# Issue and completion tracking of the expert-gate scatters on the GpSimd queue, with their pacing

A Trainium2 kernel in raw Bass, reviewed for correctness before it was run.

## The reference

~~~python
import math
import jax, jax.numpy as jnp
from jax import lax
import numpy as np
D_MODEL = 1024
BATCH = 1
SEQ = 512
DEPTH = 1
CHUNK = 64
Q_BLOCK = 128
FOX_HEADS = 8
FOX_HEAD_DIM = 64
FOX_WIDTH = FOX_HEADS * FOX_HEAD_DIM
GLA_HEADS = 4
GLA_KEY_DIM = 128
GLA_VAL_DIM = 256
GLA_QK_WIDTH = GLA_HEADS * GLA_KEY_DIM
GLA_V_WIDTH = GLA_HEADS * GLA_VAL_DIM
GLA_GATE_RANK = 16
GLA_GATE_TEMP = 16.0
GLA_NORM_EPS = 1e-5
PEER_HEADS = 8
PEER_N_KEYS = 128
PEER_N_EXPERTS = PEER_N_KEYS * PEER_N_KEYS
PEER_QUERY_DIM = 256
PEER_HALF = PEER_QUERY_DIM // 2
PEER_TOPK = 16
PEER_TOKEN_BLOCK = 128
ALPHA = (2.0 * DEPTH) ** 0.25
BETA = (8.0 * DEPTH) ** -0.25
LN_EPS = 1e-5
IN_SPLIT_SIZES = (FOX_WIDTH, FOX_WIDTH, FOX_WIDTH, FOX_HEADS,
                  GLA_QK_WIDTH, GLA_QK_WIDTH, GLA_V_WIDTH, GLA_V_WIDTH, GLA_GATE_RANK,
                  D_MODEL, D_MODEL)
IN_WIDTH = sum(IN_SPLIT_SIZES)
IN_SPLIT_POINTS = tuple(int(v) for v in np.cumsum(IN_SPLIT_SIZES)[:-1])
kernel_name = "hybrid_fox_gla_peer_block"
def layer_norm(x, gain, bias):
    xf = x.astype(jnp.float32)
    mu = jnp.mean(xf, axis=-1, keepdims=True)
    var = jnp.mean(jnp.square(xf - mu), axis=-1, keepdims=True)
    y = (xf - mu) * lax.rsqrt(var + LN_EPS)
    return (y * gain.astype(jnp.float32) + bias.astype(jnp.float32)).astype(x.dtype)
def fox_attention(q, k, v, f_logit):
    B, S, H, dh = q.shape
    log_f = jax.nn.log_sigmoid(f_logit.astype(jnp.float32))
    c = jnp.cumsum(log_f, axis=1).transpose(0, 2, 1)
    scale = dh ** -0.5
    outs = []
    for i in range(S // Q_BLOCK):
        q0, q1 = i * Q_BLOCK, (i + 1) * Q_BLOCK
        qb, kb, vb = q[:, q0:q1], k[:, :q1], v[:, :q1]
        logits = jnp.einsum('bqhd,bkhd->bhqk', qb, kb).astype(jnp.float32) * scale
        logits = logits + c[:, :, q0:q1, None] - c[:, :, None, :q1]
        q_pos = jnp.arange(q0, q1)[:, None]
        k_pos = jnp.arange(q1)[None, :]
        logits = jnp.where(k_pos <= q_pos, logits, -jnp.inf)
        probs = jax.nn.softmax(logits, axis=-1).astype(v.dtype)
        outs.append(jnp.einsum('bhqk,bkhd->bqhd', probs, vb))
    return jnp.concatenate(outs, axis=1)
def gla_chunk_attention(q, k, v, log_a):
    B, S, H, dk = q.shape
    dv = v.shape[-1]
    nc = S // CHUNK
    def to_chunks(t):
        return t.reshape(B, nc, CHUNK, *t.shape[2:]).swapaxes(0, 1)
    la = to_chunks(log_a)
    cum = jnp.cumsum(la, axis=2)
    total = cum[:, :, -1]
    k_dec = to_chunks(k).astype(jnp.float32) * jnp.exp(total[:, :, None] - cum)
    qc = to_chunks(q).astype(jnp.float32)
    vc = to_chunks(v).astype(jnp.float32)
    def step(state, inp):
        q_c, k_c, v_c, tot = inp
        state = state * jnp.exp(tot)[..., None] + jnp.einsum('bchk,bchv->bhkv', k_c, v_c)
        o_c = jnp.einsum('bchk,bhkv->bchv', q_c, state)
        return state, o_c
    init = jnp.zeros((B, H, dk, dv), jnp.float32)
    _, o = lax.scan(step, init, (qc, k_dec, vc, total))
    return o.swapaxes(0, 1).reshape(B, S, H, dv)
def peer_layer(h, w_query, sub_keys, expert_u, expert_v):
    B, S, D = h.shape
    T = B * S
    ht = h.reshape(T, D)
    q = jnp.einsum('td,dhq->thq', ht, w_query).reshape(T, PEER_HEADS, 2, PEER_HALF)
    scores = jnp.einsum('thpc,hpnc->thpn', q, sub_keys).astype(jnp.float32)
    s_top, i_top = lax.top_k(scores, PEER_TOPK)
    cand = (s_top[:, :, 0, :, None] + s_top[:, :, 1, None, :]).reshape(T, PEER_HEADS, PEER_TOPK * PEER_TOPK)
    cand_idx = (i_top[:, :, 0, :, None] * PEER_N_KEYS + i_top[:, :, 1, None, :]).reshape(T, PEER_HEADS, PEER_TOPK * PEER_TOPK)
    best, pos = lax.top_k(cand, PEER_TOPK)
    expert_idx = jnp.take_along_axis(cand_idx, pos, axis=-1)
    gates = jax.nn.softmax(best, axis=-1).astype(h.dtype)
    nb = T // PEER_TOKEN_BLOCK
    hb = ht.reshape(nb, PEER_TOKEN_BLOCK, D)
    ib = expert_idx.reshape(nb, PEER_TOKEN_BLOCK, PEER_HEADS * PEER_TOPK)
    gb = gates.reshape(nb, PEER_TOKEN_BLOCK, PEER_HEADS * PEER_TOPK)
    def block(args):
        h_blk, i_blk, g_blk = args
        u = expert_u[i_blk]
        vv = expert_v[i_blk]
        act = jax.nn.gelu(jnp.einsum('td,tkd->tk', h_blk, u), approximate=False)
        return jnp.einsum('tk,tkd->td', act * g_blk, vv)
    out = lax.map(block, (hb, ib, gb))
    return out.reshape(B, S, D)
def setup_inputs(seed: int = 0) -> dict:
    key = jax.random.key(seed)
    ks = jax.random.split(key, 17)
    f32 = jnp.float32
    nrm = lambda k, shape: jax.random.normal(k, shape, f32)
    L = DEPTH
    return {
        "x": nrm(ks[0], (BATCH, SEQ, D_MODEL)),
        "w_in": nrm(ks[1], (L, D_MODEL, IN_WIDTH)) * D_MODEL ** -0.5,
        "fox_f_bias": 3.0 + 0.5 * nrm(ks[2], (L, FOX_HEADS)),
        "gla_gate_up": nrm(ks[3], (L, GLA_GATE_RANK, GLA_QK_WIDTH)) * GLA_GATE_RANK ** -0.5,
        "gla_gate_bias": 0.1 * nrm(ks[4], (L, GLA_QK_WIDTH)),
        "gla_norm_gain": 1.0 + 0.02 * nrm(ks[5], (L, GLA_HEADS, GLA_VAL_DIM)),
        "w_out_fox": nrm(ks[6], (L, FOX_WIDTH, D_MODEL)) * FOX_WIDTH ** -0.5,
        "w_out_gla": nrm(ks[7], (L, GLA_V_WIDTH, D_MODEL)) * GLA_V_WIDTH ** -0.5,
        "w_out": nrm(ks[8], (L, D_MODEL, D_MODEL)) * (D_MODEL ** -0.5 * BETA),
        "ln1_gain": 1.0 + 0.02 * nrm(ks[9], (L, D_MODEL)),
        "ln1_bias": 0.02 * nrm(ks[10], (L, D_MODEL)),
        "peer_w_query": nrm(ks[11], (L, D_MODEL, PEER_HEADS, PEER_QUERY_DIM)) * D_MODEL ** -0.5,
        "peer_sub_keys": nrm(ks[12], (L, PEER_HEADS, 2, PEER_N_KEYS, PEER_HALF)) * PEER_HALF ** -0.5,
        "peer_expert_u": nrm(ks[13], (L, PEER_N_EXPERTS, D_MODEL)) * D_MODEL ** -0.5,
        "peer_expert_v": nrm(ks[14], (L, PEER_N_EXPERTS, D_MODEL)) * BETA,
        "ln2_gain": 1.0 + 0.02 * nrm(ks[15], (L, D_MODEL)),
        "ln2_bias": 0.02 * nrm(ks[16], (L, D_MODEL)),
    }
def reference(x, w_in, fox_f_bias, gla_gate_up, gla_gate_bias, gla_norm_gain, w_out_fox, w_out_gla,
              w_out, ln1_gain, ln1_bias, peer_w_query, peer_sub_keys, peer_expert_u, peer_expert_v,
              ln2_gain, ln2_bias):
    B, S, D = x.shape
    for l in range(DEPTH):
        proj = jnp.einsum('bsd,de->bse', x, w_in[l])
        (fq, fk, fv, ff, gq, gk, gv, gg, glr, mga, mgb) = jnp.split(proj, IN_SPLIT_POINTS, axis=-1)
        y_fox = fox_attention(fq.reshape(B, S, FOX_HEADS, FOX_HEAD_DIM),
                              fk.reshape(B, S, FOX_HEADS, FOX_HEAD_DIM),
                              fv.reshape(B, S, FOX_HEADS, FOX_HEAD_DIM),
                              ff + fox_f_bias[l])
        y_fox = jnp.einsum('bsf,fd->bsd', y_fox.reshape(B, S, FOX_WIDTH), w_out_fox[l])
        log_a = jax.nn.log_sigmoid((glr @ gla_gate_up[l] + gla_gate_bias[l]).astype(jnp.float32)) / GLA_GATE_TEMP
        o = gla_chunk_attention((gq * GLA_KEY_DIM ** -0.5).reshape(B, S, GLA_HEADS, GLA_KEY_DIM),
                                gk.reshape(B, S, GLA_HEADS, GLA_KEY_DIM),
                                gv.reshape(B, S, GLA_HEADS, GLA_VAL_DIM),
                                log_a.reshape(B, S, GLA_HEADS, GLA_KEY_DIM))
        o = o * lax.rsqrt(jnp.mean(jnp.square(o), axis=-1, keepdims=True) + GLA_NORM_EPS) * gla_norm_gain[l].astype(jnp.float32)
        o = o.reshape(B, S, GLA_V_WIDTH).astype(x.dtype) * jax.nn.silu(gg)
        y_gla = jnp.einsum('bsv,vd->bsd', o, w_out_gla[l])
        merged = jax.nn.sigmoid(mga) * y_fox + jax.nn.sigmoid(mgb) * y_gla
        mix = jnp.einsum('bsd,de->bse', merged, w_out[l])
        x = layer_norm(ALPHA * x + mix, ln1_gain[l], ln1_bias[l])
        ffn = peer_layer(x, peer_w_query[l], peer_sub_keys[l], peer_expert_u[l], peer_expert_v[l])
        x = layer_norm(ALPHA * x + ffn, ln2_gain[l], ln2_bias[l])
    return x
_drawn_inputs = setup_inputs
def setup_inputs(seed=0):
    import zlib
    import numpy as np
    out = dict(_drawn_inputs(seed))
    spreads = {}
    factors = {'gla_norm_gain': 3.729, 'ln2_gain': 2.862, 'ln2_bias': 2.858}
    for name, (base, spread) in spreads.items():
        noise = np.random.default_rng([zlib.crc32(name.encode()), seed]).standard_normal(out[name].shape)
        drawn = base * np.exp(spread * noise) if base else spread * noise
        out[name] = __import__('jax').numpy.asarray(drawn.astype(out[name].dtype))
    for name, factor in factors.items():
        out[name] = (out[name] * factor).astype(out[name].dtype)
    return out
~~~

## The kernel before

This version passed the check below.

Parts that the change does not touch are left out, as marked.

~~~python
from contextlib import ExitStack
import concourse.bass as bass
from concourse import mybir
ALU = mybir.AluOpType
ACT = mybir.ActivationFunctionType
AX = mybir.AxisListType
F32 = mybir.dt.float32
F32R = mybir.dt.float32r
BF16 = mybir.dt.bfloat16
U32 = mybir.dt.uint32
P = 128
D = 1024
S = 512
KC = D // P
TB = S // P
CHUNK = 64
NCH = S // CHUNK
FH, FD = 8, 64
GH, GK, GV = 4, 128, 256
GRANK = 16
SMALL = 32 + GRANK
GATE_TEMP = 16.0
PH = 8
NKEY = 128
TOPK = 16
HP = 2 * PH
ALPHA = 2.0 ** 0.25
EPS = 1e-5
NEG = -1e30
NEG_REPLACE = -3.0e38
QW = 1024
RING = 8
STAGE = 4
UNIT = 4
NUNIT = NKEY // UNIT
KIB = 1024
NPICK = PH * TOPK
ND = S - P
DENSE = TB - 1
HEAD_PICKS = TOPK
FILLS = 32
FIRST_FILL = 10
WT = 6
UNITS_HELD = 3
GATHER = 8
TILE_US = 5.44
Q_LATE = 4
Q_SOON = 3
POOL_TILES = 14
FIRST_BEST_US = 11.5
EXP_AT = {6: 0, 19: 1, 33: 2, 48: 3}
Q_SLOTS = 8
SC_SLOTS = 4
WIDE, NARROW = 4, 4
NCAND = WIDE * TOPK + (TOPK - WIDE) * NARROW
CHUNK_PICKS = 8
FIRST_PICK = 6
LAST_PICK = 122
LN_FIRST = 123
TAIL_TILES = 5
WARM = 3
FIRST_BESIDE, BESIDE, FIRST_SCATTER = 10, 2, 14
EARLY_CELLS, PAIR_CELLS, LATE_CELLS = 155, 216, 13
PAIR_FIRST, PAIRS = 56, 32
PAIR_END = PAIR_FIRST + 2 * PAIRS
COMBINE_AT = PAIR_FIRST - 4
HALF = S // 2
HK = KC // 2
def picks_by(v):
    return max(0, min(NPICK, (v - FIRST_PICK + 1) * NPICK // (LAST_PICK - FIRST_PICK + 1)))
def tile_due(cell):
    first = BESIDE * (POOL_TILES - FIRST_BESIDE)
    if cell < EARLY_CELLS:
        return FIRST_SCATTER + max(0, cell - first) * (PAIR_FIRST - FIRST_SCATTER) // (EARLY_CELLS - first)
    return PAIR_END + (cell - EARLY_CELLS - PAIR_CELLS) * 3 // LATE_CELLS
def product_due(cell):
    return (cell - EARLY_CELLS) * 7 * PAIRS // PAIR_CELLS + 1
def product_at(q, part):
    if part <= 1:
        return part if q == 0 else 7 * q - 1 + part
    order = 7 * q + (3, 2, 4, 5).index(part) + 2 if part < 6 else 7 * q + 8
    return order - 2 if part == 6 and q == PAIRS - 1 else order
def on_vector(tile):
    return tile >= POOL_TILES
def build(nc, xT, x, mix_stream, fox_stream, small_w, fox_f_bias, gate_up, gate_bias, gla_gain,
          ln1_gain, ln1_bias, ln2_gain, ln2_bias, keysT, expert_uT, expert_v, out):
    gate_dram = nc.dram_tensor("gate_scratch", [NKEY, P, ND], F32, kind="Internal").ap()
    act_dram = nc.dram_tensor("activation_scratch", [NKEY, P, S], F32, kind="Internal").ap()
    with ExitStack() as ctx:
        origin = (nc.sbuf_base + 127) // 128 * 128
        ctx.enter_context(nc.sbuf_tensor("arena", [P, (411 * KIB // 2 + 128) // 4], F32))
        def at(name, shape, dt, kib):
            return nc.alloc_sbuf_tensor_at(name, shape, dt, offset=origin + int(kib * KIB))
        stage = at("stage", [P, STAGE, QW], F32, 0)
        w_hi = at("w_hi", [P, RING, QW], F32R, 16)
        w_lo = at("w_lo", [P, RING, QW], F32R, 48)
        x_hi = at("x_hi", [P, KC, S], F32R, 80)
        x_lo = at("x_lo", [P, KC, S], F32R, 96)
        Q = 112
        small_sb = at("small_sb", [P, KC, SMALL], F32, Q + 0)
        glrT = at("glrT", [GRANK + 1, S], F32, Q + 1.5)
        gate_up_sb = at("gate_up_sb", [GRANK + 1, GH * GK], F32, Q + 3.5)
        later_r = at("later_r", [P, P], F32R, Q + 5.5)
        glr_parts = at("glr_parts", [P, S], F32R, Q + 12)
        up_parts = at("up_parts", [P, GH * GK], F32R, Q + 14)
# ... lines 106 to 140 left out
        cand = at("cand", [P, PH, TOPK * TOPK], F32, Q + 68)
        scat_idx = at("scat_idx", [P, DENSE, NPICK], U32, Q + 76)
        scat_gate = at("scat_gate", [P, DENSE, NPICK], F32, Q + 77.5)
        gat = at("gat", [P, GATHER, D], F32, 80)
        mix_hi = [at(f"mix_hi{j}", [P, HK, HALF], F32R, Q + 20 + 8 * j) for j in range(4)]
# ... lines 146 to 155 left out
        E = Q + 80
# ... lines 157 to 177 left out
        ijg = at("ijg", [P, 2, 3, P], F32, E + 7)
        raw_gate = at("raw_gate", [P, NPICK], F32, E + 3)
        cell_no = at("cell_no", [P, NPICK], F32, E + 3.5)
        aidx = at("aidx", [P, NPICK], U32, E + 10)
        zeros = at("zeros", [P, P], F32, E + 13)
        spare = at("spare", [P, P], F32, E + 10.5)
        eidx = at("eidx", [P, NPICK], U32, E + 0.5)
        weight = at("weight", [P, NPICK], F32, E + 1)
        act_out = [at("act_out_a", [P, S], F32, Q + 56), at("act_out_b", [P, S], F32, Q + 58)]
        stats = tiny[:, 0:48]
# ... lines 188 to 197 left out
        f_bias = tiny[0:FH, 224:225]
        g0 = tiny[:, 64:64 + NPICK]
        token = tiny[:, 226:227]
        gsum = tiny[:, 232:240]
        grec = tiny[:, 240:248]
        bank = [ctx.enter_context(nc.psum_tensor(f"bank{i}", [P, 512], F32)) for i in range(8)]
# ... lines 204 to 206 left out
        def sem(name):
            return ctx.enter_context(nc.semaphore(name))
        landed = [sem(f"landed{i}") for i in range(STAGE)]
        hi_done, split_done, quarter_used = sem("hi_done"), sem("split_done"), sem("quarter_used")
        const_made, pool_step = sem("const_made"), sem("pool_step")
        xt_in = [sem(f"xt_in{i}") for i in range(5)]
        small_in, gate_up_in, bias_in, gla_gain_in, gain_in = sem("small_in"), sem("gate_up_in"), sem("bias_in"), sem("gla_gain_in"), sem("gain_in")
        xt_hi, xt_split = sem("xt_hi"), sem("xt_split")
        sel_made, sel_ready = sem("sel_made"), sem("sel_ready")
        small_done, glr_ready, ff_ready, cum_ready = sem("small_done"), sem("glr_ready"), sem("ff_ready"), sem("cum_ready")
        aux_done, proj_evac = sem("aux_done"), sem("proj_evac")
        la_ready, kdec_ready = sem("la_ready"), sem("kdec_ready")
        warm_made = sem("warm_made")
        ind_made, tot_turned, etot_ready = sem("ind_made"), sem("tot_turned"), sem("etot_ready")
        z_parts, later_ready, la_hi_done, la_split = sem("z_parts"), sem("later_ready"), sem("la_hi_done"), sem("la_split")
        fill_done, fill_evac = sem("fill_done"), sem("fill_evac")
        fox_logits, fox_max, fox_exp, fox_norm = sem("fox_logits"), sem("fox_max"), sem("fox_exp"), sem("fox_norm")
        fox_turned, fox_pT, fox_pv, fox_hi, fox_split = sem("fox_turned"), sem("fox_pT"), sem("fox_pv"), sem("fox_hi"), sem("fox_split")
        kv_done, state_done, o_read, o_evac = sem("kv_done"), sem("state_done"), sem("o_read"), sem("o_evac")
        rms_sqrt, silu_ready, o_gated = sem("rms_sqrt"), sem("silu_ready"), sem("o_gated")
        wout_done = sem("wout_done")
        oT_done, oT_hi, oT_split = sem("oT_done"), sem("oT_hi"), sem("oT_split")
        sig_ready, merged, m_hi_done, m_split = sem("sig_ready"), sem("merged"), sem("m_hi_done"), sem("m_split")
        x_in, ln_var, ln_sqrt, x1_ready, acc_ready = sem("x_in"), sem("ln_var"), sem("ln_sqrt"), sem("x1_ready"), sem("acc_ready")
        x1T_done, x1T_hi, x1T_split = sem("x1T_done"), sem("x1T_hi"), sem("x1T_split")
        q_evac, keys_in = sem("q_evac"), sem("keys_in")
        q_part, q_tokens, q_turned = sem("q_part"), sem("q_tokens"), sem("q_turned")
        sc_done, sc_evac, first_done = sem("sc_done"), sem("sc_evac"), sem("first_done")
        best_ready, gate_exp, eidx_ready = sem("best_ready"), sem("gate_exp"), sem("eidx_ready")
        zeros_made, zero_filled, scat_ready = sem("zeros_made"), sem("zero_filled"), sem("scat_ready")
        scattered = [sem(f"scattered{b}") for b in range(DENSE)]
        gathered = [sem(f"gathered{i}") for i in range(GATHER)]
        act_got = [sem(f"act_got{i}") for i in range(NPICK // CHUNK_PICKS)]
        picked, value_split = sem("picked"), sem("value_split")
        act_written = [sem("act_written_a"), sem("act_written_b")]
        gates_in = [sem(f"gates_in{i}") for i in range(UNITS_HELD)]
        act_in = [sem(f"act_in{i}") for i in range(UNITS_HELD)]
        gelu_done, wt_mul, wt_hi_done, wt_done = sem("gelu_done"), sem("wt_mul"), sem("wt_hi_done"), sem("wt_done")
        ffn_done = sem("ffn_done")
        ln2_in, ln2_var, ln2_sqrt, y_ready, y_out = sem("ln2_in"), sem("ln2_var"), sem("ln2_sqrt"), sem("y_ready"), sem("y_out")
        act_step, dve_step = sem("act_step"), sem("dve_step")
        mix_made, mix_rounded, mix_split = sem("mix_made"), sem("mix_rounded"), sem("mix_split")
        sum_made, part_hi, part_done = sem("sum_made"), sem("part_hi"), sem("part_done")
        prod_done, kept_done, joined = sem("prod_done"), sem("kept_done"), sem("joined")
        n_proj = 9 * 4
        first_merge = n_proj
        first_wout = first_merge + 4 * KC
        first_query = first_wout + 8
        first_expert = first_query + HP
        first_value = first_expert + NKEY
        HEADS = [(0, h) for h in range(4)]
        for b in range(DENSE):
            for h in range(4):
                HEADS += [(b, h + 4)] + [(b + 1, h)] * (b + 1 < DENSE)
        CELLS = [(b, h, k) for b, h in HEADS for k in range(h * HEAD_PICKS, (h + 1) * HEAD_PICKS)]
        X_PIECES = [0, 1, 2, 4, 6, 8]
        PT_UNITS = ["fq", "fk", "z", "fv", "sfx", "tot"]
        AUX = ["z", "sfx", "tot"]
        FILL = [("gk", r) for r in range(TB)] + [("gq", r) for r in range(TB)]
        FILL += [(name, r) for name in ("gv0", "gv1", "gg0", "gg1") for r in range(TB)]
        FILL_LAG = 2
        STREAMED = ["fq", "fk", "fv", "gk", "gq", "gv0", "gv1", "gg0", "gg1"]
        first_fill = 4 * STREAMED.index("gk")
        def fill_quarters_used(halves):
            used = 0
            for h in range(halves):
                name, r = FILL[h // 2]
                if name == "gq":
                    used += h % 2
                elif r == TB - 1:
                    used += 2
            return used
        def wait_fill(eng, p):
            name, r = FILL[p]
            if name == "gq":
                eng.wait_ge(quarter_used, first_fill + 4 + r + 1)
            elif r == TB - 1:
                eng.wait_ge(quarter_used, 4 * STREAMED.index(name) + 4)
            else:
                eng.wait_ge(fill_done, sum(q != "gq" and rr < TB - 1 for q, rr in FILL[:p + 1]))
        def fox_at(i):
            c, j = divmod(i, 2 * TB)
            return 2 * c + j % 2, j // 2
        q_bank = [bank[c] for c in range(Q_LATE)] + [bank[4 + c % 2] for c in range(Q_LATE, HP)]
        score_bank = [bank[5 if c == 0 else (6, 1, 2, 3)[c % 4]] for c in range(HP)]
        def score_event(c):
            return c + 1 if c < Q_LATE else c + 2
        def wait_product(eng, name, r):
            if name in AUX:
                eng.wait_ge(aux_done, 4 * AUX.index(name) + r + 1)
            else:
                by_column = name in ("fq", "fk", "gq")
                eng.wait_ge(quarter_used, 4 * STREAMED.index(name) + (r + 1 if by_column else 4))
        def wait_split(eng, n):
            tile = n - first_expert
            if PAIR_FIRST <= tile < PAIR_END:
                eng.wait_ge(part_done, 7 * ((tile - PAIR_FIRST) // 2 + 1))
            elif on_vector(tile):
                eng.wait_ge(value_split, sum(on_vector(k) and not PAIR_FIRST <= k < PAIR_END for k in range(tile + 1)))
            else:
                eng.wait_ge(split_done, n + 1 - sum(on_vector(k) for k in range(tile + 1)))
        def part_slot(q, part):
            group = ((first_expert + PAIR_FIRST) // 4 + q) % 2
            slot = 4 * group + part // 2
            return slot, slice(part % 2 * 512, part % 2 * 512 + 512)
        block = ctx.enter_context(nc.Block())
        @block.sync
# ... lines 314 to 356 left out
        def _(pool):
            steps = [0]
            def step(ins):
                steps[0] += 1
                ins.then_inc(pool_step, 1)
                pool.wait_ge(pool_step, steps[0])
            step(nc.gpsimd.memset(ident[:], 0.0))
            step(nc.gpsimd.memset(ident_b[:], 0.0))
# ... lines 365 to 385 left out
            def split_low(n, slot, width):
                pool.wait_ge(hi_done, n + 1)
                nc.gpsimd.tensor_tensor(w_lo[:, slot, 0:width], stage[:, slot % STAGE, 0:width],
                                        w_hi[:, slot, 0:width], ALU.subtract).then_inc(split_done, 1)
            def make_head_sel():
                step(nc.gpsimd.memset(head_sel_raw[:], 0.0))
                for q in range(4):
                    ins = nc.gpsimd.affine_select(out=head_sel_raw[:], in_=head_sel_raw[:], compare_op=ALU.not_equal,
                                                  fill=-1.0, base=-32 * q, pattern=[[-1, FH], [0, P]], channel_multiplier=1)
                    if q < 3:
                        step(ins)
                ins.then_inc(sel_made, 1)
            for n in range(1, first_expert):
                if n == 1:
                    pool.wait_ge(split_done, 1)
                    pool.wait_ge(xt_split, KC)
                if n == 6:
                    make_head_sel()
                if n == first_query:
                    pool.wait_ge(x1_ready, TB - 1)
                fox = first_merge <= n < first_wout and (n - first_merge) % 4 == 3
                split_low(n, n % RING, 512 if fox else QW)
            acts = act_dram.rearrange("i j (t o) -> (i j t) o", o=1)
            rows = expert_v.rearrange("e p c -> (e p) c")
            def gather_act(k):
                nc.gpsimd.indirect_dma_start(out=weight[:, k:k + 1], out_offset=None, in_=acts,
                                             in_offset=bass.IndirectOffsetOnAxis(ap=aidx[:, k:k + 1], axis=0)
                                             ).then_inc(act_got[k // CHUNK_PICKS], 16)
            def gather_row(k):
                if k >= GATHER:
                    pool.wait_ge(picked, 2 * (k - GATHER + 1))
                nc.gpsimd.indirect_dma_start(out=gat[:, k % GATHER, :], out_offset=None, in_=rows,
                                             in_offset=bass.IndirectOffsetOnAxis(ap=eidx[:, k:k + 1], axis=0)
                                             ).then_inc(gathered[k % GATHER], 16)
            gate_cells = gate_dram.rearrange("i j (t o) -> (i j t) o", o=1)
            def scatter(cell):
                b, h, k = CELLS[cell]
                if k % HEAD_PICKS == 0:
                    pool.wait_ge(scat_ready, PH * b + h + 1)
                    if h >= 1:
                        pool.wait_ge(scattered[b], 16 * HEAD_PICKS * h)
                nc.gpsimd.indirect_dma_start(out=gate_cells,
                                             out_offset=bass.IndirectOffsetOnAxis(ap=scat_idx[:, b, k:k + 1], axis=0),
                                             in_=scat_gate[:, b, k:k + 1], in_offset=None).then_inc(scattered[b], 16)
            sent = 0
            for tile in range(POOL_TILES):
                split_low(first_expert + tile, (first_expert + tile) % RING, QW)
                if tile == FIRST_BESIDE:
                    pool.wait_ge(zero_filled, 16 * FILLS)
                if tile >= FIRST_BESIDE:
                    for _ in range(BESIDE):
                        scatter(sent)
                        sent += 1
            for cell in range(sent, NPICK * DENSE):
                if EARLY_CELLS <= cell < EARLY_CELLS + PAIR_CELLS:
                    pool.wait_ge(prod_done, product_due(cell))
                elif tile_due(cell) > tile_due(cell - 1):
                    pool.wait_ge(quarter_used, first_expert + tile_due(cell))
                scatter(cell)
            pool.wait_ge(eidx_ready, 1)
            pool.wait_ge(quarter_used, first_value)
            for k in range(4):
                gather_row(k)
            for parity in range(2):
                pool.wait_ge(act_written[parity], 16 * NKEY // 2)
            for k in range(CHUNK_PICKS):
                gather_act(k)
            acts_due = CHUNK_PICKS
            for k in range(4, NPICK):
                gather_row(k)
                while acts_due < min(NPICK, 2 * k, k + 2 * CHUNK_PICKS):
                    gather_act(acts_due)
                    acts_due += 1
        @block.tensor
        def _(pe):
            mm, tr = nc.tensor.matmul, nc.tensor.transpose
            def mm3(dst, l_hi, l_lo, r_hi, r_lo, first, last, used_before=0):
                ins = mm(dst, l_lo, r_hi, start=first, stop=False)
                if used_before:
                    ins.then_inc(quarter_used, used_before)
                mm(dst, l_hi, r_lo, start=False, stop=False)
                return mm(dst, l_hi, r_hi, start=False, stop=last)
            quarter = [0]
            def columns(dst, a_hi, a_lo, kc=KC):
                n = quarter[0]
                pe.wait_ge(split_done, n + 1)
                s = n % RING
                for k in range(kc):
                    c = slice(k * P, (k + 1) * P)
                    ins = mm3(dst, w_hi[:, s, c], w_lo[:, s, c], a_hi[:, k, :], a_lo[:, k, :], k == 0, k == kc - 1)
                quarter[0] += 1
                return ins.then_inc(quarter_used, 1)
            def rows(dsts, a_hi, a_lo):
                for q in range(4):
# ... lines 480 to 482 left out
                    for kk in range(2):
                        k = 2 * q + kk
                        c = slice(kk * 512, kk * 512 + 512)
                        for t in range(TB):
                            r = slice(t * P, (t + 1) * P)
                            ins = mm3(dsts[t][:], a_hi[:, k, r], a_lo[:, k, r], w_hi[:, s, c], w_lo[:, s, c],
                                      k == 0, k == KC - 1)
                    ins.then_inc(quarter_used, 1)
                    quarter[0] += 1
                return ins
            pe.wait_ge(warm_made, 1)
            for k in range(WARM):
# ... lines 495 to 500 left out
            for k in range(KC):
                pe.wait_ge(xt_split, k + 1)
                w = slice(k * P, (k + 1) * P)
                ins = mm3(bank[0][:], w_hi[:, 0, w], w_lo[:, 0, w], x_hi[:, k, :], x_lo[:, k, :], k == 0, k == KC - 1)
            ins.then_inc(quarter_used, 1)
            quarter[0] += 1
            for k in range(3, KC):
# ... lines 508 to 540 left out
            NS = FH * TB
            assert 8 * TB == NS
            pe.wait_ge(proj_evac, 4 * PT_UNITS.index("sfx") + 3)
            def fill(i, quarters=range(4)):
# ... lines 545 to 556 left out
                for k in [4 * half + q for q in quarters]:
                    if name == "gq":
# ... lines 559 to 564 left out
                        if k == KC - 1:
                            ins.then_inc(quarter_used, 1)
                    else:
                        n = 4 * STREAMED.index(name) + k // 2
# ... lines 569 to 573 left out
                        if r == TB - 1 and k % 2 == 1:
                            ins.then_inc(quarter_used, 1)
                        elif r < TB - 1 and k == KC - 1:
                            ins.then_inc(fill_done, 1)
# ... lines 578 to 609 left out
            for i in range(0, NS + 4, 2):
# ... lines 611 to 624 left out
                if i == 2:
                    pe.wait_ge(proj_evac, 4 * len(PT_UNITS))
                    for h in range(GH):
                        ins = tr(bank[6][:, NCH * h:NCH * h + NCH], tot_rows[:, h * GK:(h + 1) * GK], ident[0:NCH, 0:NCH])
# ... lines 629 to 701 left out
            for t in range(1, TB):
                for half in range(2):
                    for k in range(KC):
# ... lines 705 to 707 left out
                        if t == TB - 1 and k % 2 == 1:
                            ins.then_inc(quarter_used, 1)
                        elif k == KC - 1:
                            ins.then_inc(wout_done, 1)
# ... lines 712 to 736 left out
            for k in range(KC):
                w = slice(k * P, (k + 1) * P)
                ins = mm3(bank[7][:, 0:Q_LATE * P], x_hi[:, k, late], x_lo[:, k, late], w_hi[:, slots, w], w_lo[:, slots, w],
                          k == 0, k == KC - 1)
            ins.then_inc(quarter_used, Q_LATE)
            quarter[0] += Q_LATE
            for c in range(Q_LATE, HP):
# ... lines 744 to 768 left out
            def score_tile(tile):
# ... lines 770 to 774 left out
                for c in range(KC):
                    w = slice(c * P, (c + 1) * P)
                    ins = mm3(bank[tile % 2][:], w_hi[:, s, w], w_lo[:, s, w], x_hi[:, c, :], x_lo[:, c, :],
                              c == 0, c == KC - 1, 2 if tile == PAIR_END and c == 0 else 0)
                ins.then_inc(quarter_used, 1)
            low, high = slice(0, HALF), slice(HALF, S)
            moving = [(x_hi[:, 0:HK, low], x_lo[:, 0:HK, low]), (mix_hi[0], mix_lo[0]), (x_hi[:, HK:KC, low], x_lo[:, HK:KC, low]),
# ... lines 782 to 784 left out
            def product(q, part, dst, opens):
# ... lines 786 to 788 left out
                for k in range(HK):
                    c = slice(half.start + k * P, half.start + (k + 1) * P)
                    for w, m in ((w_lo, b_hi), (w_hi, b_lo), (w_hi, b_hi)):
# ... lines 792 to 794 left out
                        if part == 3 and q >= 1 and k == 0 and w is w_lo:
                            ins.then_inc(quarter_used, 2)
                return ins.then_inc(prod_done, 1)
            def first_products(q):
                if q >= 2:
# ... lines 800 to 833 left out
            for v in range(NKEY - TAIL_TILES):
                wait_split(pe, first_value + v)
                pe.wait_ge(wt_done, v + 1)
                for b in range(1, TB):
                    for half in range(2):
                        ins = value_part(v, b, half)
                ins.then_inc(quarter_used, 1)
            for v in range(NKEY - TAIL_TILES, NKEY):
                wait_split(pe, first_value + v)
# ... lines 843 to 849 left out
        def _(sc):
# ... lines 851 to 857 left out
            def round_quarter(n, slot, width, land, free):
                sc.wait_ge(landed[slot % STAGE], land)
                if free is not None:
                    sc.wait_ge(quarter_used, free)
                act_f(w_hi[:, slot, 0:width], stage[:, slot % STAGE, 0:width], ACT.Copy).then_inc(hi_done, 1)
            def ahead(n):
# ... lines 864 to 938 left out
            NS = FH * TB
# ... lines 940 to 1007 left out
            for d in range(KC):
# ... lines 1009 to 1011 left out
                ahead(first_merge + 4 * d + 5)
                sc.wait_ge(quarter_used, first_merge + 4 * d + 1)
                act_f(sig_a[:, d % 2, :], b[0][:], ACT.Sigmoid).then_inc(sig_ready, 1)
                if d >= 1:
                    round_merged(d - 1)
                ahead(first_merge + 4 * d + 7)
                if d >= 2:
                    sc.wait_ge(m_split, d - 1)
                sc.wait_ge(quarter_used, first_merge + 4 * d + 2)
                act_f(sig_b[:, d % 2, :], b[1][:], ACT.Sigmoid).then_inc(sig_ready, 1)
            ahead(first_wout + 5)
            sc.wait_ge(quarter_used, first_wout)
            sc.dma_start(ln_g1[:], ln1_gain.broadcast_to([P, D])).then_inc(gain_in, 16)
            sc.dma_start(ln_b1[:], ln1_bias.broadcast_to([P, D])).then_inc(gain_in, 16)
# ... lines 1026 to 1043 left out
            def evac_scores(e):
                sc.wait_ge(sc_done, e)
                if e <= Q_LATE:
                    act_f(score[:, e - 1, 0:DENSE, :], score_bank[e - 1][:, 0:ND].rearrange("p (t n) -> p t n", t=DENSE),
                          ACT.Copy).then_inc(sc_evac, 1)
                elif e == Q_LATE + 1:
                    act_f(score[:, :, DENSE, :], bank[7][:].rearrange("p (c n) -> p c n", c=Q_LATE),
                          ACT.Copy).then_inc(sc_evac, 1)
                else:
# ... lines 1053 to 1064 left out
            ahead(first_query + 7)
            sc.wait_ge(quarter_used, first_query + Q_LATE)
            act_f(tmp[:, 0, 0:Q_LATE * P], bank[7][:, 0:Q_LATE * P], ACT.Copy).then_inc(q_tokens, 1)
            for c in range(Q_LATE, HP):
                ahead(first_query + c + 5)
                if c == Q_LATE + 1:
                    sc.wait_ge(q_turned, 1)
                    act_f(qT[:, 0:Q_LATE, DENSE * P:S], bank[0][:, 0:Q_LATE * P].rearrange("p (c n) -> p c n", c=Q_LATE),
                          ACT.Copy).then_inc(q_evac, 1)
                    for e in range(Q_SOON + 1, Q_LATE + 1):
                        evac_scores(e)
                if c >= Q_LATE + 2:
                    evac_scores(score_event(c - 2))
                sc.wait_ge(quarter_used, first_query + c + 1)
                if c >= Q_SLOTS:
                    sc.wait_ge(sc_done, score_event(c - Q_SLOTS) if c >= Q_SLOTS + Q_LATE else Q_LATE + 1)
                act_f(qT[:, c % Q_SLOTS, :], q_bank[c][:], ACT.Copy).then_inc(q_evac, 1)
                if c == Q_LATE + 1:
                    evac_scores(Q_LATE + 1)
            ahead(first_expert + 3)
            evac_scores(score_event(HP - 2))
            evac_scores(score_event(HP - 1))
            def exp_gates(t):
                sc.wait_ge(best_ready, t + 1)
                act_f(ijg[:, t % 2, 2, :], ijg[:, t % 2, 2, :], ACT.Exp).then_inc(gate_exp, 1)
            def gelu_tile(t):
                sc.wait_ge(quarter_used, first_expert + t + 1)
                if t >= 2:
                    sc.wait_ge(act_written[t % 2], 16 * (t // 2))
                act_f(act_out[t % 2][:], bank[t % 2][:], ACT.Gelu).then_inc(gelu_done, 1)
            def store_tile(t):
                sc.wait_ge(gelu_done, t + 1)
                sc.dma_start(act_dram[t], act_out[t % 2][:]).then_inc(act_written[t % 2], 16)
            def load_acts(u):
                for parity in range(2):
                    sc.wait_ge(act_written[parity], 16 * (2 * u + 2))
                sc.dma_start(act[u % UNITS_HELD][:], act_dram[UNIT * u:UNIT * u + UNIT, :, 0:ND].rearrange("c p t -> p c t")
                             ).then_inc(act_in[u % UNITS_HELD], 16)
            def load_gates(u):
                if u == 0:
                    for b in range(DENSE):
                        sc.wait_ge(scattered[b], 16 * NPICK)
                sc.dma_start(gates[u % UNITS_HELD][:], gate_dram[UNIT * u:UNIT * u + UNIT].rearrange("c p t -> p c t")
                             ).then_inc(gates_in[u % UNITS_HELD], 16)
            def round_weight(v):
                sc.wait_ge(wt_mul, v + 1)
                if v >= WT:
                    sc.wait_ge(quarter_used, first_value + v - WT + 1)
                act_f(wt_hi[:, v % WT, :], act[v // UNIT % UNITS_HELD][:, v % UNIT, :], ACT.Copy).then_inc(wt_hi_done, 1)
            def round_part(q, part):
                n = first_expert + PAIR_FIRST + 2 * q + (part == 6)
                slot, half = part_slot(q, part)
                if q >= 2:
                    sc.wait_ge(prod_done, product_at(q - 2, part) + 1)
                else:
                    sc.wait_ge(quarter_used, first_expert + PAIR_FIRST - 4 + 4 * q)
                if part in (0, 2, 6):
                    sc.wait_ge(landed[n % STAGE], 16 * (n // STAGE + 1))
                    src = stage[:, n % STAGE, 0:512] if part == 0 else stage[:, n % STAGE, 512:1024]
                else:
                    made = (1, 3, 4, 5).index(part)
                    sc.wait_ge(sum_made, 4 * q + made + 1)
                    src = w_sum[:, q % 2, made, :]
                act_f(w_hi[:, slot, half], src, ACT.Copy).then_inc(part_hi, 1)
            def keep(q, which):
                part, b = ((0, bank[2 + q % 2]), (1, bank[6 + q % 2]), (3, bank[2 + q % 2]), (5, bank[2 + q % 2]))[which]
                sc.wait_ge(prod_done, product_at(q, part) + 1)
                if q >= 1:
                    sc.wait_ge(joined, 3 * (q - 1) + (1, 3, 2, 3)[which])
                act_f(kept[:, which, :], b[:, 0:HALF], ACT.Copy).then_inc(kept_done, 1)
            def gelu_first(q):
                sc.wait_ge(joined, 3 * q + 2)
                act_f(act_out[0][:], act_out[0][:], ACT.Gelu).then_inc(gelu_done, 1)
            def gelu_second(q):
                t = PAIR_FIRST + 2 * q + 1
                sc.wait_ge(prod_done, product_at(q, 6) + 1)
                sc.wait_ge(act_written[1], 16 * (t // 2))
                act_f(act_out[1][:, 0:HALF], bank[2 + q % 2][:, 0:HALF], ACT.Gelu)
                sc.wait_ge(joined, 3 * q + 3)
                act_f(act_out[1][:, HALF:S], act_out[1][:, HALF:S], ACT.Gelu).then_inc(gelu_done, 1)
            def scalar_pair(q):
# ... lines 1146 to 1163 left out
                else:
                    ahead(first_expert + PAIR_END + 3)
                gelu_second(q)
                store_tile(PAIR_FIRST + 2 * q + 1)
            for t in range(NKEY):
                if PAIR_FIRST <= t < PAIR_END:
                    if t == PAIR_FIRST:
                        keep(0, 0)
# ... lines 1172 to 1178 left out
                gelu_tile(t)
                ahead(first_expert + t + 4)
                store_tile(t)
                if t == COMBINE_AT:
# ... lines 1183 to 1188 left out
                if t == NKEY - 8:
                    sc.wait_ge(quarter_used, first_expert + PAIR_END)
                    load_acts(0)
                    load_acts(1)
# ... lines 1193 to 1197 left out
            for half in range(2):
                act_f(bank[half][:], x1[:, DENSE, half * 512:half * 512 + 512], ACT.Copy, scale=ALPHA).then_inc(acc_ready, 1)
            def normalize(t):
                sc.wait_ge(ln2_var, t + 1)
                act_f(sd[:, t:t + 1], mv[:, t, 1:2], ACT.Sqrt, bias=eps_col).then_inc(ln2_sqrt, 1)
            for v in range(1, NKEY):
# ... lines 1204 to 1210 left out
                if v == LN_FIRST:
                    sc.wait_ge(picked, 2 * NPICK)
                    sc.dma_start(ln_g2[:], ln2_gain.broadcast_to([P, D])).then_inc(ln2_in, 16)
                    sc.dma_start(ln_b2[:], ln2_bias.broadcast_to([P, D])).then_inc(ln2_in, 16)
# ... lines 1215 to 1219 left out
        def _(dve):
# ... lines 1221 to 1265 left out
            NS = FH * TB
# ... lines 1267 to 1334 left out
            for d in range(KC):
                b = bank[4 * (d % 2):4 * (d % 2) + 4]
                dve.wait_ge(sig_ready, 2 * d + 2)
                dve.wait_ge(quarter_used, first_merge + 4 * d + 4)
                v.tensor_tensor(sig_a[:, d % 2, :], sig_a[:, d % 2, :], b[3][:], ALU.mult)
                step(v.tensor_tensor(sig_b[:, d % 2, :], sig_b[:, d % 2, :], b[2][:], ALU.mult))
# ... lines 1341 to 1367 left out
            for t in range(TB):
                for half in range(2):
                    if t < TB - 1:
                        dve.wait_ge(wout_done, 2 * t + half + 1)
                    else:
                        dve.wait_ge(quarter_used, first_wout + 4 * half + 4)
                    c = slice(half * 512, half * 512 + 512)
                    ins = v.scalar_tensor_tensor(out=x1[:, t, c], in0=x1[:, t, c], scalar=ALPHA, in1=bank[2 * t + half][:],
# ... lines 1376 to 1398 left out
            def split_value(tile):
                n = first_expert + tile
                dve.wait_ge(hi_done, n + 1 - (2 * PAIRS if tile >= PAIR_END else 0))
                v.tensor_tensor(w_lo[:, n % RING, :], stage[:, n % STAGE, :], w_hi[:, n % RING, :],
                                ALU.subtract).then_inc(value_split, 1)
# ... lines 1404 to 1502 left out
            def add_earlier_heads(t):
                work = cand[:].rearrange("p h n -> p (h n)")
                for h in range(1, PH):
# ... lines 1506 to 1511 left out
                    step(v.tensor_reduce(weight[:, own], same, AX.X, ALU.add))
                    v.tensor_tensor(scat_gate[:, t, own], raw_gate[:, own], weight[:, own], ALU.add).then_inc(scat_ready, 1)
                    passed(0.4 + 0.85 * h)
            def cells(dst, t, width):
# ... lines 1516 to 1524 left out
            for t in range(TB):
# ... lines 1526 to 1530 left out
                if t < DENSE:
                    step(cells(scat_idx[:, t, :], t, ND))
                    v.tensor_copy(scat_gate[:, t, 0:TOPK], raw_gate[:, 0:TOPK]).then_inc(scat_ready, 1)
                    add_earlier_heads(t)
                else:
# ... lines 1536 to 1573 left out
            def join(q, which):
                t = PAIR_FIRST + 2 * q
                if which == 0:
                    dve.wait_ge(prod_done, product_at(q, 2) + 1)
                    dve.wait_ge(kept_done, 4 * q + 1)
                    dve.wait_ge(act_written[0], 16 * (t // 2))
                    v.tensor_tensor(act_out[0][:, 0:HALF], bank[4 + q % 2][:, 0:HALF], kept[:, 0, :], ALU.add).then_inc(joined, 1)
                elif which == 1:
                    dve.wait_ge(prod_done, product_at(q, 4) + 1)
                    dve.wait_ge(kept_done, 4 * q + 3)
                    v.tensor_tensor(act_out[0][:, HALF:S], bank[6 + q % 2][:, 0:HALF], kept[:, 2, :], ALU.add).then_inc(joined, 1)
# ... lines 1585 to 1632 left out
            for w in range(NKEY):
# ... lines 1634 to 1644 left out
                if w == LN_FIRST:
                    dve.wait_ge(picked, 2 * NPICK)
                    norm_stats(acc0[:], 0).then_inc(ln2_var, 1)
                if w == LN_FIRST + 2:
# ... lines 1649 to 1660 left out
def kernel(**inputs):
# ... lines 1662 to 1704 left out
    args = {k: nc.dram_tensor(f"in_{k}", a.shape, mybir.dt.from_np(a.dtype), kind="ExternalInput").ap()
            for k, a in arrays.items()}
    out = nc.dram_tensor("out_0", (S, D), F32, kind="ExternalOutput").ap()
# ... lines 1708 to 1711 left out
~~~

## The change

The 384 indirect scatters that write gate values into `gate_dram` are no longer tied to the progress of the TensorE tiles and products. They are limited to `IN_FLIGHT = 3` outstanding DMAs, each slot with its own semaphore, so a new scatter starts as soon as the one three places earlier has landed. At a head boundary the queue still waits until every earlier scatter of the same token block has landed, because a later head overwrites a repeated cell with the accumulated gate. The reader in `load_gates` waits for the final count of all three semaphores.

~~~diff
--- before.py
+++ after.py
@@ -59,9 +59,10 @@
 LN_FIRST = 123
 TAIL_TILES = 5
 WARM = 3
 FIRST_BESIDE, BESIDE, FIRST_SCATTER = 10, 2, 14
-EARLY_CELLS, PAIR_CELLS, LATE_CELLS = 155, 216, 13
+IN_FLIGHT = 3
+EARLY_CELLS, PAIR_CELLS, LATE_CELLS = 155, 208, 21
 PAIR_FIRST, PAIRS = 56, 32
 PAIR_END = PAIR_FIRST + 2 * PAIRS
 COMBINE_AT = PAIR_FIRST - 4
 HALF = S // 2
@@ -71,9 +72,9 @@
 def tile_due(cell):
     first = BESIDE * (POOL_TILES - FIRST_BESIDE)
     if cell < EARLY_CELLS:
         return FIRST_SCATTER + max(0, cell - first) * (PAIR_FIRST - FIRST_SCATTER) // (EARLY_CELLS - first)
-    return PAIR_END + (cell - EARLY_CELLS - PAIR_CELLS) * 3 // LATE_CELLS
+    return PAIR_END + (cell - EARLY_CELLS - PAIR_CELLS) * 5 // LATE_CELLS
 def product_due(cell):
     return (cell - EARLY_CELLS) * 7 * PAIRS // PAIR_CELLS + 1
 def product_at(q, part):
     if part <= 1:
@@ -233,9 +234,9 @@
         q_part, q_tokens, q_turned = sem("q_part"), sem("q_tokens"), sem("q_turned")
         sc_done, sc_evac, first_done = sem("sc_done"), sem("sc_evac"), sem("first_done")
         best_ready, gate_exp, eidx_ready = sem("best_ready"), sem("gate_exp"), sem("eidx_ready")
         zeros_made, zero_filled, scat_ready = sem("zeros_made"), sem("zero_filled"), sem("scat_ready")
-        scattered = [sem(f"scattered{b}") for b in range(DENSE)]
+        scattered = [sem(f"scattered{i}") for i in range(IN_FLIGHT)]
         gathered = [sem(f"gathered{i}") for i in range(GATHER)]
         act_got = [sem(f"act_got{i}") for i in range(NPICK // CHUNK_PICKS)]
         picked, value_split = sem("picked"), sem("value_split")
         act_written = [sem("act_written_a"), sem("act_written_b")]
@@ -419,15 +420,18 @@
                                              ).then_inc(gathered[k % GATHER], 16)
             gate_cells = gate_dram.rearrange("i j (t o) -> (i j t) o", o=1)
             def scatter(cell):
                 b, h, k = CELLS[cell]
+                if cell >= IN_FLIGHT:
+                    pool.wait_ge(scattered[cell % IN_FLIGHT], 16 * (cell // IN_FLIGHT))
                 if k % HEAD_PICKS == 0:
                     pool.wait_ge(scat_ready, PH * b + h + 1)
-                    if h >= 1:
-                        pool.wait_ge(scattered[b], 16 * HEAD_PICKS * h)
+                    if h >= 1 and CELLS[cell - 1][0] == b:
+                        for i in range(1, IN_FLIGHT):
+                            pool.wait_ge(scattered[(cell - i) % IN_FLIGHT], 16 * ((cell - i) // IN_FLIGHT + 1))
                 nc.gpsimd.indirect_dma_start(out=gate_cells,
                                              out_offset=bass.IndirectOffsetOnAxis(ap=scat_idx[:, b, k:k + 1], axis=0),
-                                             in_=scat_gate[:, b, k:k + 1], in_offset=None).then_inc(scattered[b], 16)
+                                             in_=scat_gate[:, b, k:k + 1], in_offset=None).then_inc(scattered[cell % IN_FLIGHT], 16)
             sent = 0
             for tile in range(POOL_TILES):
                 split_low(first_expert + tile, (first_expert + tile) % RING, QW)
                 if tile == FIRST_BESIDE:
@@ -436,12 +440,8 @@
                     for _ in range(BESIDE):
                         scatter(sent)
                         sent += 1
             for cell in range(sent, NPICK * DENSE):
-                if EARLY_CELLS <= cell < EARLY_CELLS + PAIR_CELLS:
-                    pool.wait_ge(prod_done, product_due(cell))
-                elif tile_due(cell) > tile_due(cell - 1):
-                    pool.wait_ge(quarter_used, first_expert + tile_due(cell))
                 scatter(cell)
             pool.wait_ge(eidx_ready, 1)
             pool.wait_ge(quarter_used, first_value)
             for k in range(4):
@@ -1101,10 +1101,10 @@
                 sc.dma_start(act[u % UNITS_HELD][:], act_dram[UNIT * u:UNIT * u + UNIT, :, 0:ND].rearrange("c p t -> p c t")
                              ).then_inc(act_in[u % UNITS_HELD], 16)
             def load_gates(u):
                 if u == 0:
-                    for b in range(DENSE):
-                        sc.wait_ge(scattered[b], 16 * NPICK)
+                    for i in range(IN_FLIGHT):
+                        sc.wait_ge(scattered[i], 16 * len(range(i, NPICK * DENSE, IN_FLIGHT)))
                 sc.dma_start(gates[u % UNITS_HELD][:], gate_dram[UNIT * u:UNIT * u + UNIT].rearrange("c p t -> p c t")
                              ).then_inc(gates_in[u % UNITS_HELD], 16)
             def round_weight(v):
                 sc.wait_ge(wt_mul, v + 1)
~~~

## The check

The check is the build for the chip, then a run in the instruction-level simulator with its race detector on. The run must end, and the outputs must be finite and agree with the reference within bounds. The ways it can end:

A. it passes
B. a data race: two accesses to the same memory (SBUF, PSUM or DRAM) that nothing orders, a PSUM bank conflict among them
C. a semaphore race: a wait that different increments can meet, or an increment or clear that is not ordered with a wait and can change what the wait sees
D. deadlock or hang: instructions wait on each other for ever, whether the build finds the cycle, the simulator stops, or the run times out
E. NaN or inf turns up in an output or on the way
F. wrong values: finite, but they differ from the reference by more than the check allows
G. a read of memory that was never written or still holds another tile's data, or an access out of bounds
H. the build refuses the kernel: no space, an operand or instruction that the hardware rules do not allow, or a check of the builder such as low-precision accumulation
I. the chip stops the program with an error

## The review, before the run

**Counts on the ring.** Cell `c` increments `scattered[c % 3]` by 16 and first waits for `16 * (c // 3)`.
- The earlier cells with the same residue number exactly `c // 3`, so each semaphore has one DMA outstanding and no wait can be met by a mixture of increments.
- For cell 16 the wait is `scattered[1] >= 80`, which covers cells 1, 4, 7, 10 and 13.
- 384 cells over 3 slots is 128 each. `load_gates` waits for `16 * len(range(i, 384, 3))` = 2048 on each semaphore, the exact final total and no larger than the old per-block total.

**Order between heads of one block.** A repeated expert makes two heads write the same `gate_dram` word, and the later head must land last.
- When the preceding cell belongs to the same block, the loop over `i = 1, 2` waits for `c-1` and `c-2`, and the ring wait covers `c-3`. For cell 16 that is `scattered[0] >= 96` (six cells up to 15) and `scattered[2] >= 80` (five cells up to 14). Everything earlier was waited for when previous cells issued.
- When the preceding head belongs to another block, for example (0,4), (1,0), (0,5), the last cell of (0,4) is `c-17`. The ring has already forced everything up to `c-3`. Only two cells of (1,0) can be in flight, and they write other token columns.
- The adjacent same-block boundaries are (0,0) to (0,4), (1,3) to (1,4), and (2,3) to (2,7). `CELLS[cell - 1][0] == b` is true at each.
- `h >= 1` short-circuits for cell 0, so index -1 is never used.

Within a head, the 16 picks are distinct experts and the partitions are distinct tokens, so three in flight cannot collide. The old code allowed more overlap.

**Source buffers.** `scat_idx` and `scat_gate` have a separate plane per block. `pool.wait_ge(scat_ready, PH * b + h + 1)` remains, and DVE increments `scat_ready` eight times per block after each head's slice. Running earlier cannot read ahead of DVE. The zero fill is still ordered by `zero_filled >= 16 * FILLS` before cell 0.

**Removed waits.** The waits on `prod_done` and `quarter_used` only paced the queue. The scatters touch no PSUM and no operand of TensorE. Before the gathers reuse `gat` (over `x_hi` and `x_lo`), `pool.wait_ge(quarter_used, first_value)` and `eidx_ready` still stand, and `act_written` still guards the activation gather.

**Deadlock.** The added waits are on DMAs the same queue has already issued, and those depend on nothing later. During tiles 10 to 13 they can delay `split_low` but not block it. The `scat_ready` order is unchanged. After `POOL_TILES`, the visible GpSimd work has only scatters before the final gathers, so waiting for DVE starves nobody.

**Dead code.** `product_due` and `tile_due` lose their visible callers. 155 + 208 + 21 is still 384.

**Least trusted place.** The old last pacing wait was for tile `120 + 12*3//13` = 122. ScalarE inherited that TensorE order through `scattered` before `load_gates(0)` wrote the `gates` buffers, whose addresses and call site are not shown. If `gates` overlaid something TensorE still read, the lost edge would be a race. At `t == NKEY - 8`, ScalarE has already run `gelu_tile(120)`, which waits for `first_expert + 121`. TensorE is in order, so all pair products have retired. What tiles 121 and later read (`x_hi`, `x_lo`, the weight ring) is fenced off separately for `gat` or is still needed by the value phase. An overlay of `gates` there is unlikely.

A second unseen risk is an omitted line that still treats `scattered[b]` as per-block. The visible users were all converted.

Chances: A 0.90, B 0.04, C 0.01, D 0.02, E 0.005, F 0.015, G 0.005, H 0.003, I 0.002.

Forecast: A

## The result

The version passed the check. It also gave the right result on a Trainium2 chip.

## An earlier try

An earlier version of this change failed with a semaphore race:

~~~text
SemaphoreRace: Pool (I-1178) waits for semaphore $187 scattered0 >= 16, which can be met by Pool (I-1167) (incremented it to 16) and also by Pool (I-1175) (incremented it to 48): on hardware the wait may pass after either.
~~~

From that version to this one:

~~~diff
--- before.py
+++ after.py
@@ -229,19 +229,19 @@
         oT_done, oT_hi, oT_split = sem("oT_done"), sem("oT_hi"), sem("oT_split")
         sig_ready, merged, m_hi_done, m_split = sem("sig_ready"), sem("merged"), sem("m_hi_done"), sem("m_split")
         x_in, ln_var, ln_sqrt, x1_ready, acc_ready = sem("x_in"), sem("ln_var"), sem("ln_sqrt"), sem("x1_ready"), sem("acc_ready")
         x1T_done, x1T_hi, x1T_split = sem("x1T_done"), sem("x1T_hi"), sem("x1T_split")
         q_evac, keys_in = sem("q_evac"), sem("keys_in")
         q_part, q_tokens, q_turned = sem("q_part"), sem("q_tokens"), sem("q_turned")
         sc_done, sc_evac, first_done = sem("sc_done"), sem("sc_evac"), sem("first_done")
         best_ready, gate_exp, eidx_ready = sem("best_ready"), sem("gate_exp"), sem("eidx_ready")
         zeros_made, zero_filled, scat_ready = sem("zeros_made"), sem("zero_filled"), sem("scat_ready")
-        scattered = [sem(f"scattered{b}") for b in range(DENSE)]
+        scattered = [sem(f"scattered{i}") for i in range(IN_FLIGHT)]
         gathered = [sem(f"gathered{i}") for i in range(GATHER)]
         act_got = [sem(f"act_got{i}") for i in range(NPICK // CHUNK_PICKS)]
         picked, value_split = sem("picked"), sem("value_split")
         act_written = [sem("act_written_a"), sem("act_written_b")]
         gates_in = [sem(f"gates_in{i}") for i in range(UNITS_HELD)]
         act_in = [sem(f"act_in{i}") for i in range(UNITS_HELD)]
         gelu_done, wt_mul, wt_hi_done, wt_done = sem("gelu_done"), sem("wt_mul"), sem("wt_hi_done"), sem("wt_done")
         ffn_done = sem("ffn_done")
         ln2_in, ln2_var, ln2_sqrt, y_ready, y_out = sem("ln2_in"), sem("ln2_var"), sem("ln2_sqrt"), sem("y_ready"), sem("y_out")
@@ -413,31 +413,30 @@
                                              in_offset=bass.IndirectOffsetOnAxis(ap=aidx[:, k:k + 1], axis=0)
                                              ).then_inc(act_got[k // CHUNK_PICKS], 16)
             def gather_row(k):
                 if k >= GATHER:
                     pool.wait_ge(picked, 2 * (k - GATHER + 1))
                 nc.gpsimd.indirect_dma_start(out=gat[:, k % GATHER, :], out_offset=None, in_=rows,
                                              in_offset=bass.IndirectOffsetOnAxis(ap=eidx[:, k:k + 1], axis=0)
                                              ).then_inc(gathered[k % GATHER], 16)
             gate_cells = gate_dram.rearrange("i j (t o) -> (i j t) o", o=1)
-            in_block = [sum(x[0] == c[0] for x in CELLS[:i + 1]) for i, c in enumerate(CELLS)]
             def scatter(cell):
                 b, h, k = CELLS[cell]
                 if cell >= IN_FLIGHT:
-                    earlier = cell - IN_FLIGHT
-                    pool.wait_ge(scattered[CELLS[earlier][0]], 16 * in_block[earlier])
+                    pool.wait_ge(scattered[cell % IN_FLIGHT], 16 * (cell // IN_FLIGHT))
                 if k % HEAD_PICKS == 0:
                     pool.wait_ge(scat_ready, PH * b + h + 1)
-                    if h >= 1:
-                        pool.wait_ge(scattered[b], 16 * HEAD_PICKS * h)
+                    if h >= 1 and CELLS[cell - 1][0] == b:
+                        for i in range(1, IN_FLIGHT):
+                            pool.wait_ge(scattered[(cell - i) % IN_FLIGHT], 16 * ((cell - i) // IN_FLIGHT + 1))
                 nc.gpsimd.indirect_dma_start(out=gate_cells,
                                              out_offset=bass.IndirectOffsetOnAxis(ap=scat_idx[:, b, k:k + 1], axis=0),
-                                             in_=scat_gate[:, b, k:k + 1], in_offset=None).then_inc(scattered[b], 16)
+                                             in_=scat_gate[:, b, k:k + 1], in_offset=None).then_inc(scattered[cell % IN_FLIGHT], 16)
             sent = 0
             for tile in range(POOL_TILES):
                 split_low(first_expert + tile, (first_expert + tile) % RING, QW)
                 if tile == FIRST_BESIDE:
                     pool.wait_ge(zero_filled, 16 * FILLS)
                 if tile >= FIRST_BESIDE:
                     for _ in range(BESIDE):
                         scatter(sent)
                         sent += 1
@@ -1097,20 +1096,20 @@
                 sc.wait_ge(gelu_done, t + 1)
                 sc.dma_start(act_dram[t], act_out[t % 2][:]).then_inc(act_written[t % 2], 16)
             def load_acts(u):
                 for parity in range(2):
                     sc.wait_ge(act_written[parity], 16 * (2 * u + 2))
                 sc.dma_start(act[u % UNITS_HELD][:], act_dram[UNIT * u:UNIT * u + UNIT, :, 0:ND].rearrange("c p t -> p c t")
                              ).then_inc(act_in[u % UNITS_HELD], 16)
             def load_gates(u):
                 if u == 0:
-                    for b in range(DENSE):
-                        sc.wait_ge(scattered[b], 16 * NPICK)
+                    for i in range(IN_FLIGHT):
+                        sc.wait_ge(scattered[i], 16 * len(range(i, NPICK * DENSE, IN_FLIGHT)))
                 sc.dma_start(gates[u % UNITS_HELD][:], gate_dram[UNIT * u:UNIT * u + UNIT].rearrange("c p t -> p c t")
                              ).then_inc(gates_in[u % UNITS_HELD], 16)
             def round_weight(v):
                 sc.wait_ge(wt_mul, v + 1)
                 if v >= WT:
                     sc.wait_ge(quarter_used, first_value + v - WT + 1)
                 act_f(wt_hi[:, v % WT, :], act[v // UNIT % UNITS_HELD][:, v % UNIT, :], ACT.Copy).then_inc(wt_hi_done, 1)
             def round_part(q, part):
                 n = first_expert + PAIR_FIRST + 2 * q + (part == 6)
~~~

## Which parts matter

Each of these was run through the same check:

- the change without its part at lines 237 to 237 (from `scattered = [sem(f"scattered{b}") for b in range(DENSE)]`) of the kernel before: passed the check
- the change without its part at lines 423 to 429 (from `if k % HEAD_PICKS == 0:`) of the kernel before: passed the check
- the change without its part at lines 440 to 443 (from `if EARLY_CELLS <= cell < EARLY_CELLS + PAIR_CELLS:`) of the kernel before: passed the check

## Why

**One semaphore per in-flight slot.** The earlier try decides this place. It already kept three scatters in flight, but counted them on one semaphore per token block: `pool.wait_ge(scattered[CELLS[earlier][0]], 16 * in_block[earlier])`.

`HEADS` starts with (0, 0), so cells 0, 1 and 2 all increment `scattered0`. Cell 3 then waits for `scattered0 >= 16`, meaning cell 0. The tool reported that this wait can be met by an increment to 16 and also by one to 48, so it does not say which scatter landed.

The page "DMA: Bandwidth & Descriptors" of the Trainium skill gives the hardware reason. A DMA's 16 counts come from engines that finish independently, and two DMAs sharing a semaphore can fill each other's count.

This version increments `scattered[cell % IN_FLIGHT]` and waits for `16 * (cell // IN_FLIGHT)`. Before cell `c` issues, exactly `c // 3` scatters have used that slot, so the wait asks for the full total issued on it. No other outstanding increment can meet it. Asking for one more multiple of 16 would make cell 3 wait for 32 when only cell 0 has been issued on that slot, and the queue would hang (not run).

**The old per-block form is also sound.** The run without lines 423 to 429 passed with per-block increments and no pacing. That run cannot have kept the inserted ring wait: cell 4 would wait for `scattered[1] >= 16` before any block-1 cell had issued.

There, `pool.wait_ge(scattered[b], 16 * HEAD_PICKS * h)` is again the full total issued on that semaphore. `load_gates` fits both forms, since 384 / 3 = 128 = `NPICK` and both totals are 2048. So the ring is not what makes the check pass. What matters in these two forms is that every wait on `scattered` asks for everything issued so far on its semaphore.

**Head boundaries.** A later head may write a word of `gate_dram` that an earlier head of the block wrote.
- When the two heads are adjacent, the loop waits for cells `c-1` and `c-2`, and the ring wait covers `c-3` and, through earlier waits, everything before it.
- When another block's head lies between them, the nearest cell of the same block is `c-17`, which the ring has already forced to land.

At an adjacent boundary, dropping the loop would leave two scatters unordered against the first cells of the new head (not run).

**Pacing.** The run that kept the `prod_done` and `quarter_used` waits passed, and so did this version without them. They were not needed for correctness here, and together with the ring they did no harm. With them gone, `tile_due` and `product_due`, the visible users of the new `PAIR_CELLS` and `LATE_CELLS`, have no visible caller.

**Semaphore list.** The run without the change at line 237 passed because `DENSE = TB - 1 = 3` equals `IN_FLIGHT`. With another `IN_FLIGHT` the two lists would differ (not run).

**Not settled.** The runs without the boundary loop had the old `scattered[b]` wait in its place, so it is not shown whether the race detector compares the scattered addresses, or whether this input has repeated experts that the wait protects. Nothing shown measures the time gained.

## On a chip

A simulator pass leaves open how the engines of several scatters in flight interleave on hardware; the DMA page of the Trainium skill says the ordering a kernel author has between DMAs is a wait on the full count, and the printed code has such waits after the zero fill, between the heads of a block and before the first gate load. This version did give the right result on a Trainium2 chip, but that result does not show whether a repeated expert ever met a boundary with writes in flight.

## The review in hindsight

The forecast of A was right. The deciding step was "each semaphore has one DMA outstanding and no wait can be met by a mixture of increments", backed by the count for cell 16. The earlier try failed on exactly the property that step checks.

The boundary analysis, split into adjacent and interleaved heads, agrees with the code, as does the total of 2048 for `load_gates`. The review called the removed waits pacing only, and the runs with and without them bear that out. The place it trusted least, the `gates` buffers without the inherited TensorE order, raised no report in the passing runs.

It did not observe that `DENSE` and `IN_FLIGHT` are both 3, so that the semaphore list is the same before and after. That has no effect on the forecast.

## What to carry to other kernels

When a queue is changed to keep N DMAs in flight, give each slot its own semaphore and wait on it before the slot is used again, or, on a shared one, wait for the full total issued so far and issue no more on it until that wait passes. A wait whose count takes in some but not all of the DMAs in flight together on one semaphore does not say which DMA landed, and in the earlier try the simulator reported such a wait as a semaphore race. When increments are moved to other semaphores, recompute every wait and final total, and watch for two constants that merely happen to be equal.
